# A change to a kernel

A Trainium2 kernel in raw Bass for eight cores. Each change is traced through the code before it is run; then its result is given, and at the end why.

## The reference

~~~python
import jax, jax.numpy as jnp
from jax import lax
import numpy as np
D_MODEL = 2048
BATCH = 4
SEQ = 4096
DEPTH = 1
POOL_WIDTH = D_MODEL // 2
POOL_WINDOWS = (2, 4, 8, 16)
N_POOL_GROUPS = len(POOL_WINDOWS)
POOL_GROUP = POOL_WIDTH // N_POOL_GROUPS
CONV_WIDTH = D_MODEL // 2
CONV_KERNEL = 31
D_FF = ((8 * D_MODEL // 3 + 255) // 256) * 256
N_BRANCHES = 2
IN_WIDTH = POOL_WIDTH + 2 * CONV_WIDTH + N_BRANCHES * D_MODEL
FFN_RESIDUAL_WEIGHT = 0.5
EPS = 1e-6
kernel_name = "gated_pool_conformer_macaron_block"
def rmsnorm(x, g):
    xf = x.astype(jnp.float32)
    y = xf * lax.rsqrt(jnp.mean(xf * xf, axis=-1, keepdims=True) + EPS)
    return (y * g.astype(jnp.float32)).astype(x.dtype)
def layernorm(x, g, b):
    xf = x.astype(jnp.float32)
    mu = jnp.mean(xf, axis=-1, keepdims=True)
    var = jnp.mean(jnp.square(xf - mu), axis=-1, keepdims=True)
    y = (xf - mu) * lax.rsqrt(var + EPS)
    return (y * g.astype(jnp.float32) + b.astype(jnp.float32)).astype(x.dtype)
def swiglu_ffn(h, w_in, w_out):
    gate, up = jnp.split(h @ w_in, 2, axis=-1)
    return (jax.nn.silu(gate) * up) @ w_out
def causal_multiscale_pool(u):
    S = u.shape[1]
    uf = u.astype(jnp.float32)
    cs = jnp.pad(jnp.cumsum(uf, axis=1), ((0, 0), (1, 0), (0, 0)))
    t = jnp.arange(S)
    outs = []
    for g, w in enumerate(POOL_WINDOWS):
        sl = slice(g * POOL_GROUP, (g + 1) * POOL_GROUP)
        lo = jnp.maximum(t + 1 - w, 0)
        window_sum = cs[:, 1:, sl] - jnp.take(cs[:, :, sl], lo, axis=1)
        count = jnp.minimum(t + 1, w).astype(jnp.float32)[None, :, None]
        outs.append(window_sum / count - uf[..., sl])
    return jnp.stack(outs, axis=2).astype(u.dtype)
def causal_depthwise_conv(u, k, b):
    C = u.shape[-1]
    y = lax.conv_general_dilated(
        u, k.reshape(CONV_KERNEL, 1, C).astype(u.dtype),
        window_strides=(1,), padding=[(CONV_KERNEL - 1, 0)],
        dimension_numbers=("NWC", "WIO", "NWC"), feature_group_count=C)
    return y + b
def mixer_block(h, w_in, b_in, pool_w_grp, pool_scale, pool_w_proj,
                conv_dw, conv_b, conv_ln_g, conv_ln_b, conv_w_proj, w_out):
    B, S, _ = h.shape
    z = h @ w_in + b_in
    u_pool = z[..., :POOL_WIDTH]
    u_conv = z[..., POOL_WIDTH:POOL_WIDTH + 2 * CONV_WIDTH]
    g_logits = z[..., POOL_WIDTH + 2 * CONV_WIDTH:]
    pooled = causal_multiscale_pool(u_pool)
    mixed = jnp.einsum("bsgc,gcd->bsgd", pooled, pool_w_grp).reshape(B, S, POOL_WIDTH)
    a = (mixed * pool_scale) @ pool_w_proj
    glu = u_conv[..., :CONV_WIDTH] * jax.nn.sigmoid(u_conv[..., CONV_WIDTH:])
    c = causal_depthwise_conv(glu, conv_dw, conv_b)
    c = jax.nn.silu(layernorm(c, conv_ln_g, conv_ln_b))
    bb = c @ conv_w_proj
    g_a, g_b = jnp.split(g_logits, N_BRANCHES, axis=-1)
    merged = jax.nn.sigmoid(g_a) * a + jax.nn.sigmoid(g_b) * bb
    return merged @ w_out
def setup_inputs(seed: int = 0) -> dict:
    key = jax.random.key(seed)
    ks = jax.random.split(key, 24)
    f32 = jnp.float32
    def nrm(k, shape, fan_in, scale=1.0):
        return (jax.random.normal(k, shape, f32) * (scale * fan_in ** -0.5)).astype(f32)
    def gain(k, shape):
        return (1.0 + 0.02 * jax.random.normal(k, shape, f32)).astype(f32)
    L = DEPTH
    return {
        "x": jax.random.normal(ks[0], (BATCH, SEQ, D_MODEL), f32),
        "ffn1_norm": gain(ks[1], (L, D_MODEL)),
        "ffn1_w_in": nrm(ks[2], (L, D_MODEL, 2 * D_FF), D_MODEL),
        "ffn1_w_out": nrm(ks[3], (L, D_FF, D_MODEL), D_FF),
        "mix_norm": gain(ks[4], (L, D_MODEL)),
        "w_in": nrm(ks[5], (L, D_MODEL, IN_WIDTH), D_MODEL),
        "b_in": (0.02 * jax.random.normal(ks[6], (L, IN_WIDTH), f32)).astype(f32),
        "pool_w_grp": nrm(ks[7], (L, N_POOL_GROUPS, POOL_GROUP, POOL_GROUP), POOL_GROUP),
        "pool_scale": gain(ks[8], (L, POOL_WIDTH)),
        "pool_w_proj": nrm(ks[9], (L, POOL_WIDTH, D_MODEL), POOL_WIDTH),
        "conv_dw": nrm(ks[10], (L, CONV_KERNEL, CONV_WIDTH), CONV_KERNEL),
        "conv_b": (0.02 * jax.random.normal(ks[11], (L, CONV_WIDTH), f32)).astype(f32),
        "conv_ln_g": gain(ks[12], (L, CONV_WIDTH)),
        "conv_ln_b": (0.02 * jax.random.normal(ks[13], (L, CONV_WIDTH), f32)).astype(f32),
        "conv_w_proj": nrm(ks[14], (L, CONV_WIDTH, D_MODEL), CONV_WIDTH),
        "w_out": nrm(ks[15], (L, D_MODEL, D_MODEL), D_MODEL),
        "ffn2_norm": gain(ks[16], (L, D_MODEL)),
        "ffn2_w_in": nrm(ks[17], (L, D_MODEL, 2 * D_FF), D_MODEL),
        "ffn2_w_out": nrm(ks[18], (L, D_FF, D_MODEL), D_FF),
        "final_norm": gain(ks[19], (D_MODEL,)),
    }
def reference(x, ffn1_norm, ffn1_w_in, ffn1_w_out, mix_norm, w_in, b_in,
              pool_w_grp, pool_scale, pool_w_proj, conv_dw, conv_b, conv_ln_g, conv_ln_b,
              conv_w_proj, w_out, ffn2_norm, ffn2_w_in, ffn2_w_out, final_norm):
    for l in range(DEPTH):
        x = x + FFN_RESIDUAL_WEIGHT * swiglu_ffn(rmsnorm(x, ffn1_norm[l]), ffn1_w_in[l], ffn1_w_out[l])
        x = x + mixer_block(rmsnorm(x, mix_norm[l]), w_in[l], b_in[l],
                            pool_w_grp[l], pool_scale[l], pool_w_proj[l],
                            conv_dw[l], conv_b[l], conv_ln_g[l], conv_ln_b[l],
                            conv_w_proj[l], w_out[l])
        x = x + FFN_RESIDUAL_WEIGHT * swiglu_ffn(rmsnorm(x, ffn2_norm[l]), ffn2_w_in[l], ffn2_w_out[l])
    return rmsnorm(x, final_norm)
~~~

## The kernel

This version passes the check below. Parts that the changes do not touch are left out, as marked.

~~~python
from collections import deque
from contextlib import ExitStack
import numpy as np
import concourse.bass as bass
import concourse.mybir as mybir
from concourse.bass_utils import run_bass_kernel_spmd
F32 = mybir.dt.float32
BF16 = mybir.dt.bfloat16
F16 = mybir.dt.float16
AF = mybir.ActivationFunctionType
ALU = mybir.AluOpType
D = 2048
# ... lines 13 to 20 left out
CHUNKS = (7, 7, 8)
CBASE = (0, 14, 28)
POOLW = 1024
CONVW = 1024
# ... lines 25 to 65 left out
class Prog:
# ... lines 67 to 79 left out
    def _deps(self, eng, reads, writes):
        need = {}
        def add(tok):
            if tok is None:
# ... lines 84 to 87 left out
            if need.get(key, 0) < val:
# ... lines 89 to 102 left out
        for key, val in need.items():
            if self.seen[eng].get(key, 0) < val:
# ... lines 105 to 107 left out
    def op(self, eng, fn, reads=(), writes=(), semkey=None, incval=1):
        waits = self._deps(eng, reads, writes)
        key = semkey if semkey is not None else eng
# ... lines 111 to 146 left out
class Weights:
    def __init__(self, P, raw, dr, plan, staged):
# ... lines 149 to 151 left out
        self.after = {}
        self.asked = []
# ... lines 154 to 161 left out
        lo = self.pos + (self.pos % size)
        old = self.ends[self.freed - 1] if self.freed else 0
        return lo + size - old <= 2 * NRAW, lo, size
    def send(self, key):
        name, idx = key
        _, lo, size = self.fits(key)
# ... lines 168 to 174 left out
        if name in self.staged:
            assert self.staged[name][idx].w is not None
            self.P.op(SP, lambda e: e.dma_start(out=dst, in_=src), reads=[self.staged[name][idx]], writes=bufs,
                      semkey=self.semk[SP][h], incval=16)
        else:
            self.P.op(POOL, lambda e: e.dma_start(out=dst, in_=src), reads=self.after.get(len(self.units), ()),
                      writes=bufs, semkey=self.semk[POOL][h], incval=16)
        self.units.append(Unit(dst, bufs))
    def pump(self):
        if self.plan is None:
# ... lines 185 to 187 left out
    def get(self, name, idx):
        n = len(self.asked)
        self.asked.append((name, idx))
        if self.plan is None:
            self.send((name, idx))
        else:
            assert self.plan[n] == (name, idx)
            self.pump()
            assert len(self.units) > n
        return self.units[n]
    def release(self, k=1):
        self.freed += k
        self.pump()
def emit_program(nc, st, dr, plan):
    P = Prog(nc, st)
# ... lines 203 to 219 left out
    def view(lo, shape, dt):
        n = int(np.prod(shape))
        sz = 4 if dt is F32 else 2
        ap = BIG[:, lo // 4:(lo + n * sz) // 4]
        if dt is not F32:
# ... lines 225 to 234 left out
    HA, HB, HC = Half(), Half(), Half()
    HA.i, HA.T, HA.w, HA.np, HA.off = 0, TA, TA // 4, 2, HALO
    HB.i, HB.T, HB.w, HB.np, HB.off = 1, TB, TB // 2, 1, 0
    HC.i, HC.T, HC.w, HC.np, HC.off = 0, TB, TB // 2, 1, 0
    FG = ((0, 2), (2, 4), (4, 6), (6, 7))
    class Forms:
        def __init__(self, name, lo, w, np_):
            self.w = w
            v = view(lo, (8, np_, 7 * w), BF16).rearrange("p k n (f w) -> p k n f w", w=w)
            self.v = [v[:, :, p] for p in range(np_)]
            self.b = [[[region(f"{name}{p}_{k}_{g}", lo + ((k * np_ + p) * 7 + a) * w * 2, (z - a) * w * 2)
                        for g, (a, z) in enumerate(FG)] for k in range(8)] for p in range(np_)]
# ... lines 247 to 250 left out
    HFA = Forms("HFA", XA0, HA.w, 2)
    HIA = Forms("HIA", YA0, HA.w, 2)
    FX = Forms("FX", XB0, HB.w, 1)
    FY = Forms("FY", YB0, HB.w, 1)
# ... lines 255 to 263 left out
    UTA = [Tile4(f"uta{i}", UTA0 + i * 16 * HA.w, HA.w) for i in range(8)]
    UTB = [Tile4(f"utb{i}", UTB0 + i * 16 * HB.w, HB.w) for i in range(4)]
    XTA = [Tile4(f"xta{i}", XA0 + 33792 + i * 16 * HA.w, HA.w) for i in range(4)]
    XTX = [Tile4(f"xtx{i}", XB0 + i * 8192, HB.w) for i in range(7)]
    XTY = Tile4("xty", YB0 + 49152, HB.w)
# ... lines 269 to 280 left out
    THA = Temp("tha", THA0, HA.w)
    THB = Temp("thb", THB0, HB.w)
    class Row:
        def __init__(self, name, lo, n, dt=F32, m=1):
            sz = 4 if dt is F32 else 2
# ... lines 286 to 318 left out
        lo = (XB0 + 33792, YB0)[S]
        mx.MX = view(lo, (8, TB), BF16)
        mx.b_MX = [region(f"mx{S}_{j}", lo + j * TB * 2, TB * 2) for j in range(8)]
        lo = (XB0 + 33792 + 16384, YB0 + 49152)[S]
        mx.PLD = view(lo, (2, TB), BF16)
        mx.b_P = [region(f"pld{S}_{j}", lo + j * TB * 2, TB * 2) for j in range(2)]
        lo = (XB0 + 32768, YB0 + 7168)[S]
        mx.CN = view(lo, (8, TB), BF16)
        mx.b_CN = [region(f"cn{S}_{j}", lo + j * TB * 2, TB * 2) for j in range(8)]
        lo = (XB0, YB0 + 7168 + 16384)[S]
# ... lines 329 to 332 left out
    for n, (p, k) in enumerate((p, k) for p in range(2) for k in range(7 + (p == 0))):
        lo = YA0 + 4224 * n if n < 14 else THA0 + 4 * HA.w
# ... lines 335 to 339 left out
    for a in range(n):
        lo, hi, _ = marks[order[a]]
        for c in range(a + 1, n):
            l2, h2, b2 = marks[order[c]]
            if l2 >= hi:
# ... lines 345 to 350 left out
    W = Weights(P, raw, dr, plan, b_stage)
# ... lines 352 to 371 left out
    state = {"bank": 0, "tmp": 0, "stg": 0, "pe": 0.0, "dve": 0.0, "ut": 0, "mix": 0, "set": 0, "bg": 0.0, "slow": 0.0, "gate": "bg", "begun": False, "ffn": False, "cg2": False}
# ... lines 373 to 383 left out
    def nbank(hold=False):
        i = state["bank"]
        while i in held:
            i = (i + 1) % NBANK
        state["bank"] = (i + 1) % NBANK
# ... lines 389 to 391 left out
    def rot(key, lst):
        i = state[key] % len(lst)
        state[key] += 1
# ... lines 395 to 397 left out
    def vec(cost, fn, reads, writes):
        state["dve"] = max(state["dve"], state["pe"] - 3.0) + cost
# ... lines 400 to 415 left out
    def run_bg():
        while state["dve"] <= state["pe"]:
            for q, gate in ((bg, "bg"), (slow, "slow")):
                if q and state[gate] <= state["pe"]:
                    state["gate"] = gate
# ... lines 421 to 436 left out
    def later(us, fn):
        timed.append((state["pe"] + us, fn))
        timed.sort(key=lambda x: x[0])
    def idle(us):
        state[state["gate"]] = max(state["dve"], state["pe"]) + us
    def run_timed(key=None):
        while timed and (timed[0][0] <= state["pe"] or key in pending):
# ... lines 444 to 454 left out
    def mms(bank, w, pairs, reads, start, stop):
        run_timed()
        d = banks[bank][:, 0:w]
        def fn(e):
            ins = None
            last = len(pairs) - 1
            for i, (a, r) in enumerate(pairs):
                ins = e.matmul(d, a, r, start=(start and i == 0), stop=(stop and i == last), skip_group_check=True)
            return ins
        P.op(PE, fn, reads=reads, writes=[b_bank[bank]])
        state["pe"] += len(pairs) * (w / 2400.0 + 0.0025)
    def bk(bank, w):
        return banks[bank][:, 0:w]
    def ones_sum(rhs, rbufs, bank, w, start, stop):
        P.op(PE, lambda e: e.matmul(bk(bank, w), ONES[:], rhs, start=start, stop=stop),
             reads=rbufs + [b_ONES], writes=[b_bank[bank]])
        state["pe"] += 4 * w / 2400.0
# ... lines 472 to 487 left out
    def stats_later(h, T, us, then=None):
        pending.add(h)
        def fin():
            all_stats(h, T)
            pending.discard(h)
            if then is not None:
# ... lines 494 to 497 left out
    def make_sums(ws, sm, nk, part):
        L = nk * 128
        rq = ws.ap.rearrange("p (q l) -> p q l", q=4)
        rb = ws.bufs
        if part == 0:
            vt(c2(L), sm.d[:, 0:L], rq[:, 0, :], rq[:, 3, :], ALU.add, rb, [sm.b[2]])
        elif part == 1:
# ... lines 505 to 507 left out
    def arm(forms, ws):
        for B in (1, 2, 5, 6):
            mms(B, forms.w, [(ws.ap[:, 0:128], forms.rhs(3, 0, 0))], ws.bufs + [forms.buf(3, 0, 0)], True, True)
    def seven(ws, sm, nk, forms, tiles, nxt, mid=None, first=None, ahead=None):
        L = nk * 128
        w = forms.w
        rawv = ws.ap.rearrange("p (q l) -> p q l", q=4)
        for p in range(len(tiles)):
            lo = 4 * state["set"]
            state["set"] ^= 1
# ... lines 518 to 520 left out
            for step, ((kind, a), f) in enumerate(PRODUCTS):
                if kind == "raw":
                    A, rb = rawv[:, a, :], ws.bufs
                elif kind == "rs":
                    A, rb = sm.rs[:, a, :], sm.b[0:1]
                elif kind == "es":
# ... lines 527 to 533 left out
                cuts = () if first is None or p > 0 and len(first) == 1 else first
                if step == 0:
# ... lines 536 to 538 left out
                    begun = state["begun"]
                    state["begun"] = False
                    if ahead is not None and p == 0:
# ... lines 542 to 546 left out
                        state["begun"] = True
# ... lines 548 to 553 left out
                elif step == 1:
                    act(t[:, 0, :], bk(U, w), AF.Copy, [b_bank[U]], [tb[0]])
                elif step == 2:
# ... lines 557 to 559 left out
                elif step == 4:
# ... lines 561 to 563 left out
                elif step == 6:
# ... lines 565 to 569 left out
                if mid is not None:
                    mid(step, p)
                if nxt is not None and p == len(tiles) - 1 and step in (2, 4, 6):
# ... lines 573 to 576 left out
    def make_forms(forms, k, p, th=None):
        v, b = forms.v[p], forms.b[p][k]
        w = forms.w
        s = v[:, k, 0:2, :]
        x, bx = (v[:, k, 4:6, :], b[2]) if th is None else (th.t, th.b)
        vt(c2(2 * w), v[:, k, 2:4, :], x[:, ::-1, :], s, ALU.subtract, [b[0], bx], [b[1]])
        vt(c2(w), v[:, k, 6, :], v[:, k, 0, :], v[:, k, 1, :], ALU.add, [b[0]], [b[3]])
        vt(c2(2 * w), v[:, k, 4:6, :], s, x, ALU.add, [b[0], bx], [b[2]])
    def late_all():
        while late:
            late.popleft()()
    class Ffn:
        def __init__(self, nm, h, hf, hid, src, dst, un=False):
            self.un = un
            self.hold = {}
            win, self.h, self.hf, self.hid = nm + "_w_in", h, hf, hid
            self.src, self.dst = src, dst
            A = h is HA
            self.sm = SMA if A else SMB
            self.th = THA if A else THB
            self.ut = UTA if A else UTB
            self.n = 0
            self.sets = []
            for c, np_ in enumerate(CHUNKS):
                for i in range(np_):
                    for gu in range(2):
                        self.sets.append((win, 2 * (CBASE[c] // 2 + i) + gu, 8))
                for m in range(8):
                    self.sets.append((nm + "_o16", c * 8 + m, np_))
            self.slot = {}
            self.stop = None
            self.follow = None
            self.first = None
        def fetch(self, n):
            if n < len(self.sets) and n not in self.slot:
                name, idx, nk = self.sets[n]
                self.slot[n] = W.get(name, idx)
        def next_sums(self, part):
            n = self.n + 1
            if n == len(self.sets) and self.follow is not None:
                self.follow.sums(part)
            if n >= len(self.sets) or n == self.stop:
                return
            self.fetch(n)
            make_sums(self.slot[n], self.sm, self.sets[n][2], part)
        def sums(self, part):
            n = self.n
            self.fetch(n)
            make_sums(self.slot[n], self.sm, self.sets[n][2], part)
        def first_sums(self):
            for part in range(3):
                self.sums(part)
        def run_set(self, forms, tiles, mid=None, first=None, ahead=False):
            n = self.n
            if ahead and len(tiles) == 1:
                self.fetch(n + 1)
            unit = self.slot[n + (len(tiles) == 1)] if ahead else None
            seven(self.slot[n], self.sm, self.sets[n][2], forms, tiles, self.next_sums, mid, first, unit)
            self.n += 1
# ... lines 636 to 642 stand in the diff
                self.arm()
            for i in range(lo, CHUNKS[c] if hi is None else hi):
                while c == 0 and i in (2, 3) and len(each) > 8 * h.np * (3 - i):
                    each.popleft()()
                tg = [rot("ut", ut) for _ in range(h.np)]
                wait = {}
                def scale(p, t):
                    rs = RS[h.i][:, p * 2 * w:(p + 1) * 2 * w]
                    vt(c1(4 * w), t.rows(), t.rows(), rs.unsqueeze(1).to_broadcast([128, 2, 2 * w]), ALU.mult,
                       t.b + [b_RS[h.i]], t.b)
                def silu(t):
                    late.append(lambda: act(t.t[:, 1:3, :], t.t[:, 1:3, :], AF.Silu, t.b[1:3], t.b[1:3]))
                    late.append(lambda: act(t.t[:, 0::3, :], t.t[:, 0::3, :], AF.Silu, t.b[0::3], t.b[0::3]))
                def gate_mid(step, p, tg=tg, wait=wait):
                    if step == 6:
                        wait[p] = p in self.hold
                    if step == 6 and not wait[p]:
                        if self.un:
                            scale(p, tg[p])
                        silu(tg[p])
# ... lines 663 to 668 stand in the diff
                    g, u, th = tg[p], tu[p], self.th
                    if part == 0:
                        vs(c1(2 * w), th.t, u.t[:, 1:3, :], 0.5, g.t[:, 1:3, :], ALU.mult, ALU.mult,
                           u.b[1:3] + g.b[1:3], [th.b])
                    else:
                        vs(c1(2 * w), self.hid.v[p][:, i, 0:2, :], u.t[:, 0::3, :], 0.5, g.t[:, 0::3, :],
                           ALU.mult, ALU.mult, u.b[0::3] + g.b[0::3], [self.hid.b[p][i][0]])
                        make_forms(self.hid, i, p, th)
                def up_mid(step, p, tg=tg, product=product, wait=wait):
                    if wait[p]:
                        if step == 6:
                            self.hold.get(p, each).extend(
                                [lambda: None, lambda: scale(p, tg[p]), lambda: None,
                                 lambda: (silu(tg[p]), late_all()), lambda: None, lambda: scale(p, tg[p]),
                                 lambda: product(p, 0), lambda: product(p, 1)])
                    elif step == 3 and self.un:
                        scale(p, tg[p])
                    elif step == 4 or step == 6:
                        product(p, step // 2 - 2)
                self.run_set(self.hf, tu, up_mid)
                stage()
            while len(to_stage) % 8:
                stage()
            late_all()
        def xrows(self, nm, m, p):
# ... lines 694 to 722 stand in the diff
                    dma(ap, t.rows(), t.b, db, t.sem)
# ... lines 724 to 731 stand in the diff
                def plus_x(p, m=m, tc=tc, xm=xm):
                    t, x = tc[p], xm[p]
                    vt(c1(4 * w), t.rows(), t.rows(), x.rows(), ALU.add, t.b + x.b, t.b)
                def fin(p, m=m, tc=tc, xm=xm):
                    t, x = tc[p], xm[p]
                    work = [lambda: square(p, 0, m, t, x)]
                    if un is not None:
                        more = [lambda a=a: gain(p, a, m, t) for a in range(2)]
                        work = work + more if m < 7 else more + work
                    late4.extend(work)
                def gain(p, a, m, t):
                    k = m + 8 * a
                    H, b_H = ((HPA, b_HPA), (HPB, b_HPB))[h.i]
                    act(H[:, k, p * 2 * w:(p + 1) * 2 * w], t.rows()[:, a, :], AF.Copy,
                        t.b[2 * a:2 * a + 2] + [b_CST], [b_H[k]], scale=cst(un + k))
                def square(p, early, m, t, x):
                    qs, order = (slice(1, 3), slice(None, None, -1)) if early else (slice(0, 4, 3), slice(None))
                    bt, bx = t.b[qs], x.b[qs]
                    act(x.t[:, qs, :], t.t[:, qs, :], AF.Square, bt, bx)
                    rs = RS[h.i][:, p * 2 * w:(p + 1) * 2 * w].rearrange("q (n w) -> q n w", w=w)[:, order, :]
                    if m == 0 and early:
                        vec(c2(2 * w), lambda e: e.tensor_copy(out=rs, in_=x.t[:, qs, :]), bx, [b_RS[h.i]])
                    elif m < 7 or early or homes is None:
                        vt(c1(2 * w), rs, rs, x.t[:, qs, :], ALU.add, bx + [b_RS[h.i]], [b_RS[h.i]])
                def mid(step, p, fin=fin, plus_x=plus_x, m=m, tc=tc, xm=xm):
                    if full and step == 3 and p == np_ - 1 and m < 7:
                        for q in range(np_):
                            load_x(m + 1, q)
                    if step == 4 and xts:
                        plus_x(p)
                        if plus and m < 7:
                            load_x(m + 1, p)
                    if step == 5 and full:
                        late4.append(lambda: square(p, 1, m, tc[p], xm[p]))
                    if step == 6:
                        if full:
                            fin(p)
                        if homes is None:
                            put(m, p, tc[p])
                self.run_set(self.hid, tc, mid, [(0, np_n - 1)] if m == 0 else None, m == 0)
# ... lines 772 to 778 stand in the diff
        th = THA if forms is HFA else THB
        v, b = forms.v[p], forms.b[p][k]
        for kk, half, out, ob in ((0, 0, v[:, k, 0, :], b[0]), (1, 1, v[:, k, 1, :], b[0]),
                                  (0, 1, th.t[:, 0, :], th.b), (1, 0, th.t[:, 1, :], th.b)):
            vs(c1(w), out, rows[kk][:, half * w:(half + 1) * w], cst(cg + k + 8 * kk),
               RS[h][:, t0 + half * w:t0 + (half + 1) * w], ALU.mult, ALU.mult,
               rbufs + [b_RS[h], b_CST], [ob])
        make_forms(forms, k, p, th)
    def pair_rows(nm, h, k):
        return dr[nm + "AB"[h]].rearrange("q (a m) t -> q a m t", a=2)[:, :, k, :]
    def pair_load(nm, h, k, tiles):
        r = tiles[k % 2]
        dma(r.t, pair_rows(nm, h, k), [b_D[nm][h][k + 8 * a][p] for a in range(2) for p in range(2)], [r.b], r.sem)
    def prep_stats(nm, h):
        def use(k):
            r = ROWP[k % 2]
            act(r.t, r.t, AF.Square, [r.b], [r.b])
            for a in range(2):
                rs, x = RS[h][:, 0:TB], r.t[:, a, :]
                if k == 0 and a == 0:
                    vec(c2(TB), lambda e, x=x, rs=rs: e.tensor_copy(out=rs, in_=x), [r.b], [b_RS[h]])
                else:
                    vt(c1(TB), rs, rs, x, ALU.add, [r.b, b_RS[h]], [b_RS[h]])
        for k in range(10):
            def step(k=k):
                if k >= 2:
                    use(k - 2)
                if k < 8:
                    pair_load(nm, h, k, ROWP)
                idle(8.0)
            bg.append(step)
        bg.append(lambda: idle(6.0))
        bg.append(lambda: all_stats(h, TB))
    def prep_forms(nm, h, cg, forms, tiles=None, pace=0.0):
        tiles = tiles or ROWP
        for k in range(10):
            def step(k=k):
                if k >= 2:
                    r = tiles[(k - 2) % 2]
                    norm_forms(forms, k - 2, 0, [r.t[:, 0, :], r.t[:, 1, :]], [r.b], cg, h)
                if k < 8:
                    pair_load(nm, h, k, tiles)
                idle(4.0 if k < 2 and not pace else pace)
            bg.append(step)
    LNV = ((CG.t[:, 0:TB], CG.b, CG.sem), (CC.t, CC.b, CC.sem))
    def conv_bg(S):
        cur = {}
        def load(j):
            t = CG2[S] if state["ffn"] and cur.get(j - 1) is CG else CG
            cur[j] = t
            state["cg2"] = max(state["cg2"], t is not CG)
            bufs = [b_GD[0][j]] + ([b_GD[1][j]] if S else [])
            if S == 0:
                dma(t.t, dr["GD0"][j], bufs, [t.b], t.sem)
            else:
                dma(t.t[:, 0:HALO], dr["GD0"][j][:, TB:TA], bufs, [t.b], t.sem)
                dma(t.t[:, HALO:HALO + TB], dr["GD1"][j], bufs, [t.b], t.sem)
        def tap(j, t):
# ... lines 837 to 841 left out
            if t == 6 and j < 7 and state["ffn"]:
# ... lines 843 to 866 left out
        def leave(g):
            if g is not CG:
                state["cg2"] = False
        def square_add(c, cb, sq, sb_):
# ... lines 871 to 877 left out
            def first():
                add(mu, b_RS[S], c, cb)
                idle(2.0)
            def second():
                act(sq, c, AF.Square, [cb], [sb_])
# ... lines 883 to 921 left out
        def last():
# ... lines 923 to 925 left out
        return ready, last
    def ln_bg(S):
# ... lines 928 to 945 left out
        def steps(j):
# ... lines 947 to 951 left out
            todo.appendleft(lambda: after(j))
            idle(3.0)
        def after(j):
# ... lines 955 to 965 left out
    def proj(ws, m, h, hb, t0, w, nk=NKD, kw=128):
        bank = nbank()
        mms(bank, w, [(ws.ap[:, k * kw + m * 128:k * kw + (m + 1) * 128], h[:, k, t0:t0 + w]) for k in range(nk)],
            ws.bufs + list(hb[0:nk]), True, True)
        return bank
    def ntmp():
        return rot("tmp", TMPS[state["mix"]])
# ... lines 973 to 976 left out
    def sig(bank, w, S, t0, c, un, out=None, ob=None):
        src, sbf = mul_rs(bank, w, S, t0) if un else (bk(bank, w), b_bank[bank])
        if out is None and un:
            out, ob = src, sbf
        elif out is None:
# ... lines 982 to 985 left out
    def mix_a(S, un, F, hook=None):
        state["mix"] = S + 1
# ... lines 988 to 996 left out
        for j in range(8):
# ... lines 998 to 1000 left out
            def gate(bank, s, j=j, ts=ts):
                t0, w = gs[s]
                ts[s] = sig(bank, w, S, t0, C_BIN + 16 + j, un)
            def value(bank, s, j=j, go=go, ts=ts):
                t0, w = gs[s]
                src, sbf = mul_rs(bank, w, S, t0) if un else (bk(bank, w), b_bank[bank])
# ... lines 1007 to 1009 left out
            for unit, fn in (((POOLW + CONVW) // 128 + j, gate), (POOLW // 128 + j, value)):
                ws = W.get("w_in", unit)
                first = j == 0 and fn is gate
                bks = [nbank(True) for _ in gs] if first else []
                for s in range(len(bks)):
                    t0, w = gs[s]
                    mms(bks[s], w, [(ws.ap[:, k * 128:(k + 1) * 128], H[:, k, t0:t0 + w]) for k in early],
                        ws.bufs + [b_H[k] for k in early], True, False)
                for s in range(len(gs)):
                    t0, w = gs[s]
                    if first:
                        bank = bks[s]
                        held.discard(bank)
                        mms(bank, w, [(ws.ap[:, k * 128:(k + 1) * 128], H[:, k, t0:t0 + w]) for k in (7, 15)],
                            ws.bufs + [b_H[7], b_H[15]], False, True)
                    else:
                        bank = proj(ws, 0, H, b_H, t0, w)
                    evac(S, bank, lambda fn=fn, bank=bank, s=s: fn(bank, s))
                    run_bg()
                W.release()
            if deferred:
                run_timed(S)
            dma(dr[f"GD{S}"][j], go.t[:, lo:lo + T], [go.b], [b_GD[S][j]], go.sem)
            conv_ready(j)
        def pool_items(gi, m):
            w = 2 << gi
            src = UU
            for step in range(gi + 1):
                sh = 1 << step
                dst = PT[step % 2]
                a = 2 * sh - 1
                paced.append(lambda src=src, dst=dst, sh=sh, a=a: vt(
                    c1(HALO + TB), dst.t[:, a:HALO + TB], src.t[:, a:HALO + TB], src.t[:, a - sh:HALO + TB - sh],
                    ALU.add, [src.b], [dst.b]))
                src = dst
            lo = 16 if S == 0 else 0
            if S == 0:
                paced.append(lambda src=src: vt(
                    0.2, src.t[:, 32:48], src.t[:, 32:48], CST[:, C_INVC + gi * 16:C_INVC + (gi + 1) * 16], ALU.mult,
                    [src.b, b_CST], [src.b]))
                paced.append(lambda src=src: vt(
                    0.2, mx.PLD[:, m, 0:16], src.t[:, 32:48], UU.t[:, 32:48], ALU.subtract, [src.b, UU.b], [mx.b_P[m]]))
            paced.append(lambda src=src: vs(
                c1(TB), mx.PLD[:, m, lo:TB], src.t[:, HALO + lo:HALO + TB], 1.0 / w, UU.t[:, HALO + lo:HALO + TB],
                ALU.mult, ALU.subtract, [src.b, UU.b], [mx.b_P[m]]))
        def pace(n):
            while paced and n:
                paced.popleft()()
                n -= 1
        def u_block(b, m):
            j = 2 * b + m
            wu = W.get("w_in", j)
            lo = 0 if S == 0 else HALO
            if S == 1:
                act(UU.t[:, 16:32], UH[:, j, :], AF.Copy, [b_UH[j]], [UU.b])
                P.op(POOL, lambda e: e.memset(UU.t[:, 0:16], 0.0), writes=[UU.b])
            for t0, w in gs:
                bank = proj(wu, 0, H, b_H, t0, w)
                src, sbf = mul_rs(bank, w, S, t0) if un else (bk(bank, w), b_bank[bank])
                act(UU.t[:, lo + t0:lo + t0 + w], src, AF.Identity, [sbf, b_CST], [UU.b], bias=cst(C_BIN + j))
                run_bg()
            W.release()
            if S == 0:
                act(UH[:, j, :], UU.t[:, TA - 16:TA], AF.Copy, [UU.b], [b_UH[j]])
                vec(0.2, lambda e: e.tensor_scalar(out=UU.t[:, 0:HALO], in0=UU.t[:, 0:HALO], scalar1=cst(C_MASK),
                                                   scalar2=None, op0=ALU.mult), [UU.b, b_CST], [UU.b])
            pool_items(b, m)
        def store(st_, nm, bufs, j):
            dma(dr[nm][S, j], st_.t, [st_.b], [bufs[S][j]], st_.sem)
        def gate_m(j, left):
            ws = W.get("w_in", (POOLW + 2 * CONVW + D) // 128 + j)
            st_ = rot("stg", STG)
            for t0, r0 in rg:
                bank = proj(ws, 0, H, b_H, t0, 512)
                sig(bank, 512, S, t0, C_BIN + 40 + j, un, st_.t[:, r0:r0 + 512], st_.b)
                pace((len(paced) + left - 1) // left)
                left -= 1
# ... lines 1087 to 1107 stand in the diff
        for cb in range(8):
            gates = {}
            for j in (2 * cb, 2 * cb + 1):
                wg = W.get("w_in", (POOLW + 2 * CONVW) // 128 + j)
                for t0, r0 in rg:
                    bank = proj(wg, 0, H, b_H, t0, 512)
# ... lines 1114 to 1119 stand in the diff
            for m in range(2):
                j = 2 * cb + m
                st_ = rot("stg", STG)
                for t0, r0 in rg:
                    bank = proj(wp, m, mx.MX, mx.b_MX, r0, 512, 8, 256)
                    g, gb = gates[j, r0]
                    vt(c1(512), st_.t[:, r0:r0 + 512], bk(bank, 512), g, ALU.mult, [b_bank[bank], gb], [st_.b])
                    run_bg()
                store(st_, "MD", b_MD, j)
            W.release()
        return conv_last
    def load_cn():
        mx = MXS[1]
        for q in range(4):
            dma(mx.CN[:, 2 * q:2 * q + 2, :], dr["CN"][:, 2 * q:2 * q + 2, :], b_CND[2 * q:2 * q + 2],
                mx.b_CN[2 * q:2 * q + 2], s_cn[q])
    def mix_b(S):
        state["mix"] = 0
        mx = MXS[S]
        off = (HALO, 0)[S]
        x1 = dr["X1" + "AB"[S]]
        def staged(j):
            out = []
            for q, (nm, bufs) in enumerate((("SD", b_SD), ("MD", b_MD))):
                t = STGB[(2 * j + q) % 6]
                dma(t.t, dr[nm][S, j], [bufs[S][j]], [t.b], t.sem)
                out.append(t)
            return out
        live = {j: staged(j) for j in range(2)}
        for cb in range(8):
            ws = W.get("conv_w_proj", cb)
            for m in range(2):
                j = 2 * cb + m
                if j + 2 < NKD:
                    live[j + 2] = staged(j + 2)
                sg, ma = live.pop(j)
                for s in range(2):
                    sl = slice(s * 512, (s + 1) * 512)
                    bank = proj(ws, m, mx.CN, mx.b_CN, s * 512, 512, 8, 256)
                    t = ntmp()
                    vt(c1(512), t.t, bk(bank, 512), sg.t[:, sl], ALU.mult, [b_bank[bank], sg.b], [t.b])
                    vt(c1(512), mx.MG[:, j, sl], t.t, ma.t[:, sl], ALU.add, [t.b, ma.b], [mx.b_MG[j][s]])
                    run_bg()
            W.release()
        def load(j):
            t = MR[j % 4]
            dma(t.t, x1[:, j, off:off + TB], b_D["X1"][S][j], [t.b], t.sem)
            return t
        rows = {j: load(j) for j in range(2)}
        for j in range(NKD):
            ws = W.get("w_out", j)
            if j + 2 < NKD:
                rows[j + 2] = load(j + 2)
            r = rows.pop(j)
            bks = [nbank(True) for _ in range(2)]
            cuts = [(0, NKD - 2), (NKD - 2, NKD)] if j == 0 else [(0, NKD)]
            for lo, hi in cuts:
                for s in range(2):
                    sl = slice(s * 512, (s + 1) * 512)
                    mms(bks[s], 512, [(ws.ap[:, k * 128:(k + 1) * 128], mx.MG[:, k, sl]) for k in range(lo, hi)],
                        ws.bufs + [mx.b_MG[k][s] for k in range(lo, hi)], lo == 0, hi == NKD)
                    if hi < NKD:
# ... lines 1182 to 1185 left out
            W.release()
# ... lines 1187 to 1239 left out
    for p in range(2):
        for k in range(8):
            src = pair_rows("x", 0, k)[:, :, p * 528:(p + 1) * 528]
            if X0[p, k] is None:
# ... lines 1244 to 1249 left out
    F = Ffn("ffn1", HA, HFA, HIA, "x", "X1", un=True)
    W.after = {1: b_X0[0, 6], 2: b_X0[1, 4]}
    F.fetch(0)
    def start_forms(p, k):
        w = HA.w
# ... lines 1255 to 1266 left out
        else:
            vt(c1(528), rs, rs, x, ALU.add, [b, b_RS[0]], [b_RS[0]])
    for k in range(8):
        start_forms(0, k)
    F.first_sums()
    start_forms(1, 0)
    F.first = [(k, k + 1) for k in range(7)]
    each.extend([lambda k=k: start_forms(1, k) for k in range(1, 8)])
    F.hold = {0: [], 1: []}
    def known(p, then=()):
        sum_up(0, [(p * 528 + s * 264, 264) for s in range(2)])
        held_back = F.hold.pop(p)
        n = max(len(then), len(held_back) + 4)
        a = list(then) + [lambda: None] * (n - len(then))
        b = [lambda: None] * 4 + held_back + [lambda: None] * (n - 4 - len(held_back))
        each.extendleft([lambda x=x, y=y: (x(), y()) for x, y in zip(a, b)][::-1])
    squares = [[lambda k=k, a=a, p=p: start_square(p, k, a) for k in range(8) for a in range(2)] for p in range(2)]
    gap = [lambda: None] * 4
    each.extend(squares[0] + gap)
    each.append(lambda: known(0, squares[1] + gap))
    each.append(lambda: known(1))
    state["pe"] = state["dve"]
    for c in range(3):
        F.chunk_in(c)
        F.chunk_out(c, un=C_N2)
    stats_later(0, TA, 4.0)
    prep_stats("x", 1)
    prep_forms("x", 1, C_N1, FY)
    F = Ffn("ffn1", HB, FY, FX, "x", "X1")
    conv_last = mix_a(0, True, F)
    flush(bg)
    inline[0] = state["ffn"] = True
    conv_last()
    for c in range(3):
        state["ffn"] = c < 2
        F.chunk_in(c)
        F.chunk_out(c, un=C_N2)
    flush(bg)
    stats_later(1, TB, 10.0)
    ln_bg(0)
    def between():
        need_cn(0)
        mix_b(0)
        stats_later(0, TB, 30.0, lambda: prep_forms("X2", 0, C_N3, FX))
    F = Ffn("ffn2", HC, FX, FY, "X2", "X2")
    conv_last = mix_a(1, True, F, between)
    flush(bg)
    inline[1] = state["ffn"] = True
    conv_last()
    ln_bg(1)
    for c in range(2):
        F.chunk_in(c)
        F.chunk_out(c)
    need_cn(1)
    load_cn()
    F.stop = F.n + 2
    F.chunk_in(2, 0, 1)
    mix_b(1)
# ... lines 1325 to 1346 stand in the diff
        ones_sum(RS[1][:, sl], [b_RS[1]], bank, 512, True, False)
    for (sl, q, _), bank in zip(halves, bks):
        ones_sum(last.t[:, q, :], [last.b[q]], bank, 512, False, True)
    for (sl, q, b), bank in zip(halves, bks):
        act(RS[1][:, sl], bk(bank, 512), AF.Sqrt, [b_bank[bank], b_CST], [b], bias=cst(C_EPS))
        vec(512 * 6 / 960.0, lambda e, sl=sl: e.reciprocal(out=RS[1][:, sl], in_=RS[1][:, sl]), [b], [b])
    b_half = [b for _, _, b in halves]
    for m in range(8):
        for a in range(2):
            t = homes[m]
            rows, bt = t.rows()[:, a, :], t.b[2 * a:2 * a + 2]
            k = m + 8 * a
            vs(c1(TB), rows, rows, cst(C_NF + k), RS[1][:, 0:TB], ALU.mult, ALU.mult, bt + b_half + [b_CST], bt)
            dma(dr["outB"][:, k, :], rows, bt, b_D["out"][1][k], t.sem)
    P.wait_for(SP, [b for h in b_D["out"] for row in h for b in row])
    if plan is not None:
        P.emit_all()
    return W.asked
SHAPES = {
    "ffn1_w_in": (44, 4096), "ffn2_w_in": (44, 4096), "w_in": (INW // 128, 2048), "w_out": (16, 2048),
    "pool_w_grp": (4, 512), "pool_w_proj": (8, 2048), "conv_w_proj": (8, 2048),
}
def build_nc(plan):
    nc = bass.Bass("TRN2", target_bir_lowering=False)
    dr = {}
    def din(name, shape):
        dr[name] = nc.dram_tensor(name, list(shape), F32, kind="ExternalInput").ap()
    def dint(name, shape, dt=F32):
        dr[name] = nc.dram_tensor(name, list(shape), dt, kind="Internal").ap()
    din("xA", (128, NKD, TA))
    din("xB", (128, NKD, TB))
    din("cst", (128, NCST))
    for nm, (n, c) in SHAPES.items():
        din(nm, (n, 128, c))
    for nm in ("ffn1_w_out", "ffn2_w_out"):
        parts = []
        for c, np_ in enumerate(CHUNKS):
            din(f"{nm}{c}", (8, 128, 4 * np_ * 128))
            parts += [dr[f"{nm}{c}"][m] for m in range(8)]
        dr[nm] = parts
        dr[nm[0:4] + "_o16"] = []
        for c, np_ in enumerate(CHUNKS):
            t = nc.dram_tensor(f"{nm[0:4]}_o16_{c}", [8, 128, 4 * np_ * 128], F16, kind="Internal").ap()
            dr[nm[0:4] + "_o16"] += [t[m] for m in range(8)]
    dint("X1A", (128, NKD, TA))
    dint("X1B", (128, NKD, TB))
    dint("X2A", (128, NKD, TB))
    dint("X2B", (128, NKD, TB))
    dint("GD0", (8, 128, TA))
    dint("GD1", (8, 128, TB))
    dint("CD", (2, 8, 128, TB))
    dint("CN", (128, 8, TB), BF16)
    for nm in ("SD", "MD"):
        dint(nm, (2, NKD, 128, TB), BF16)
    for h in "AB":
        dr["out" + h] = nc.dram_tensor("out" + h, [128, NKD, TB], F32, kind="ExternalOutput").ap()
    with ExitStack() as st:
        asked = emit_program(nc, st, dr, plan)
    return nc, asked
def pack_consts(inp, hf):
    c = np.zeros((128, NCST), np.float32)
# ... lines 1408 to 1423 left out
    for gi in range(4):
        w = 2 << gi
        for t in range(16):
            c[:, C_INVC + gi * 16 + t] = 1.0 / (w if hf else min(t + 1, w))
    return c
def quads(w, kpairs, mpairs):
# ... lines 1430 to 1432 left out
    out = np.empty((len(mpairs), 128, 4, len(kpairs), 128), np.float32)
# ... lines 1434 to 1437 left out
def make_in_maps(inp):
    x = np.asarray(inp["x"], np.float32)
    shared = {}
    half = [(k, k + HK) for k in range(HK)]
    for nm in ("ffn1", "ffn2"):
        win = np.asarray(inp[nm + "_w_in"], np.float32).reshape(D, 2 * DFF)
        wout = np.asarray(inp[nm + "_w_out"], np.float32).reshape(DFF, D)
        mp = []
        for c, np_ in enumerate(CHUNKS):
            jp = [(CBASE[c] + i, CBASE[c] + np_ + i) for i in range(np_)]
# ... lines 1448 to 1451 left out
    def plain(w, K, M, n):
        w = np.asarray(w, np.float32).reshape(K // 128, 128, M // n, n)
        return np.ascontiguousarray(w.transpose(2, 1, 0, 3)).reshape(M // n, 128, -1)
# ... lines 1455 to 1458 left out
    g = np.asarray(inp["pool_w_grp"], np.float32).reshape(4, 2, 128, 256)
    shared["pool_w_grp"] = np.ascontiguousarray(g.transpose(0, 2, 1, 3)).reshape(4, 128, 512)
    small = {k: np.asarray(v, np.float32) for k, v in inp.items()
# ... lines 1462 to 1465 left out
    for c in range(8):
# ... lines 1467 to 1469 left out
        halo = x[b, t0 - HALO:t0, :] if hf else np.zeros((HALO, D), np.float32)
        xs = np.concatenate([halo, xs]).reshape(HALO + 2 * TB, NKD, 128).transpose(2, 1, 0)
        m = {"xA": np.ascontiguousarray(xs[:, :, 0:TA]), "xB": np.ascontiguousarray(xs[:, :, TA:]), "cst": csts[hf]}
# ... lines 1473 to 1476 left out
def unpack(res, c):
    hf = c % 2
    y = np.concatenate([res[n].transpose(2, 1, 0).reshape(TB, D) for n in OUTS])
    return y, slice(hf * 2 * TB, (hf + 1) * 2 * TB)
_NC_CACHE = {}
def kernel(**inputs):
# ... lines 1483 to 1488 left out
    out = np.empty((BATCH, SEQ, D), np.float32)
# ... lines 1490 to 1493 left out
~~~

## The check

Each version is built for the chip and then run in the instruction-level simulator with its race detector on. The run must end, and the outputs must be finite and agree with the reference within bounds. A version can fail by a data race, a semaphore race, a deadlock, NaN or inf, wrong values, a read of memory that it has not written, or a refusal by the build. The simulator fills memory that was never written with NaN and refuses most reads of bytes that still belong to an earlier tile.

## Change 1, to the kernel above

~~~diff
--- before.py
+++ after.py
@@ -636,7 +636,7 @@
             W.release()
         def arm(self):
             arm(self.hf, self.slot[self.n])
-        def chunk_in(self, c, lo=0, hi=None):
+        def chunk_in(self, c, lo=0, hi=None, homes=None, stats=True):
             h, ut = self.h, self.ut
             w = h.w
             if c == 0:
@@ -663,6 +663,8 @@
                 self.run_set(self.hf, tg, gate_mid, self.first)
                 self.first = None
                 tu = [rot("ut", ut) for _ in range(h.np)]
+                if i == CHUNKS[c] - 1:
+                    self.before_out(c, homes, stats)
                 while i == 7 and state["cg2"]:
                     slow.popleft()()
                 def product(p, part, i=i, tg=tg, tu=tu):
@@ -694,29 +696,31 @@
             h = self.h
             d = dr[nm + "AB"[h.i]].rearrange("q (a m) t -> q a m t", a=2)
             return d[:, :, m, p * 2 * h.w:(p + 1) * 2 * h.w], [b_D[nm][h.i][m + 8 * a][p] for a in range(2)]
-        def chunk_out(self, c, un=None, homes=None, stats=True):
-            h, ut = self.h, self.ut
-            w, np_ = h.w, h.np
+        def before_out(self, c, homes=None, stats=True):
+            h, ut, np_ = self.h, self.ut, self.h.np
             full = c == len(CHUNKS) - 1 and stats
             plus = c == 0 and self.src != self.dst
-            np_n = CHUNKS[c]
-            g = [ut[i * np_:(i + 1) * np_] for i in range(4)]
-            xts, cts = [], [g[i] for i in (2, 3, 0, 1)]
-            after = 2
+            n0 = state["ut"] // np_ % 4
+            g = [ut[i % 4 * np_:(i % 4 + 1) * np_] for i in range(n0, n0 + 4)]
+            xts, cts, after = [], g, n0
             if homes is not None:
-                cts, xts = [[t] for t in homes], [[t] for t in ut[1:4]]
-            elif full and h is HA:
-                xts, cts = [XTA[0:2], XTA[2:4], g[3]], g[0:3]
+                cts, xts = [[t] for t in homes], [t for t in g if t[0] not in homes]
             elif full:
-                xts, cts = [[XTY], g[3]], g[0:3]
+                xts, cts = [g[0]] + ([XTA[0:2], XTA[2:4]] if h is HA else [[XTY]]), g[1:4]
             elif plus:
-                xts, cts, after = [g[3]], [g[2], g[0], g[1]], 1
-            elif c == 2:
-                cts, after = g, 0
+                xts, cts, after = g[0:1], g[1:4], n0 + 3
             def load_x(m, p):
                 t = xts[m % len(xts)][p]
                 ap, db = self.xrows(self.src if plus else self.dst, m, p)
                 dma(t.rows(), ap, db, t.b, t.sem)
+            for p in range(np_ if xts else 0):
+                load_x(0, p)
+            self.out = full, plus, cts, xts, after, load_x
+        def chunk_out(self, c, un=None, homes=None):
+            h, ut = self.h, self.ut
+            w, np_ = h.w, h.np
+            np_n = CHUNKS[c]
+            full, plus, cts, xts, after, load_x = self.out
             def put(m, p, t):
                 ap, db = self.xrows(self.dst, m, p)
                 if full or plus:
@@ -724,8 +728,6 @@
                 else:
                     P.op(POOL, lambda e: e.dma_start(out=ap, in_=t.rows(), accum_op=ALU.add),
                          reads=t.b, writes=db, semkey=t.sem2, incval=16)
-            for p in range(np_ if xts else 0):
-                load_x(0, p)
             for m in range(8):
                 tc = cts[m % len(cts)]
                 xm = xts[m % len(xts)] if xts else None
@@ -772,7 +774,8 @@
             for q in (late, late4):
                 while q:
                     q.popleft()()
-            state["ut"] = after * np_
+            state["ut"] = after % 4 * np_
+            return xts
     def norm_forms(forms, k, p, rows, rbufs, cg, h):
         w = forms.w
         t0 = p * 2 * w
@@ -1087,21 +1090,23 @@
                 run_bg()
             W.release()
             store(st_, "SD", b_SD, j)
-        def grp(gi, ws):
+        def grp(gi):
+            ws = W.get("pool_w_grp", gi)
             for m in range(2):
                 j = 2 * gi + m
                 for _, r0 in rg:
                     bank = proj(ws, m, mx.PLD, mx.b_P, r0, 512, 2, 256)
                     act(mx.MX[:, j, r0:r0 + 512], bk(bank, 512), AF.Copy, [b_bank[bank], b_CST], [mx.b_MX[j]],
                         scale=cst(C_PSC + j))
+            W.release()
             run_bg()
         for b in range(4):
             for m in range(2):
                 u_block(b, m)
+                if m == 0 and b > 0:
+                    grp(b - 1)
                 for q in range(2):
                     gate_m(4 * b + 2 * m + q, 4 - 2 * q)
-            grp(b, W.get("pool_w_grp", b))
-            W.release()
         if hook is not None:
             hook()
             state["mix"] = S + 1
@@ -1114,6 +1119,8 @@
                     gates[j, r0] = sig(bank, 512, S, t0, C_BIN + 24 + j, un)
                     run_bg()
                 W.release()
+            if cb == 0:
+                grp(3)
             wp = W.get("pool_w_proj", cb)
             if cb == 7:
                 F.first_sums()
@@ -1325,22 +1332,22 @@
     stats_later(1, TB, 30.0)
     F.first_sums()
     F.arm()
-    F.chunk_in(2, 1)
+    F.chunk_in(2, 1, stats=False)
     run_timed(1)
     prep_forms("X2", 1, C_N3, FX, ROWX, 5.0)
     F.follow = Ffn("ffn2", HB, FX, FY, "X2", "X2")
-    F.chunk_out(2, stats=False)
+    F.chunk_out(2)
     flush(bg)
     final_bg(0)
     F = F.follow
     for c in range(3):
-        F.chunk_in(c)
         homes = XTX + [UTB[0]] if c == 2 else None
+        F.chunk_in(c, homes=homes)
         if c == 2:
             act(CNT.t[:, 0:1], cst(C_EPS), AF.Sqrt, [b_CST], [CNT.b])
-        F.chunk_out(c, homes=homes)
+        x_tiles = F.chunk_out(c, homes=homes)
     flush(bg)
-    last = UTB[1 + 7 % 3]
+    last = x_tiles[7 % 3][0]
     halves = [(slice(0, 512), 0, Buf("rs0")), (slice(512, 1024), 3, Buf("rs1"))]
     bks = [nbank(True) for _ in halves]
     for (sl, q, _), bank in zip(halves, bks):
~~~

### Trace

1. The diff in order.
 - `chunk_in` takes `homes, stats`.
 - On the last `i`, after `tu` is rotated and before the up set, it calls `before_out`.
 - `before_out` picks the `ut` groups from the rotation position `n0` and issues `load_x(0, p)` early. `chunk_out` takes the choice from `self.out`, drops its own first load, sets `state["ut"] = after % 4 * np_` and returns `xts`.
 - `grp` now gets and releases its own weight. `grp(b - 1)` runs after `u_block(b, 0)`, and `grp(3)` runs inside `cb == 0`, after the hook.
 - At the tail, `stats=False` and `homes` move to `chunk_in`, and `last` becomes `x_tiles[7 % 3][0]`.

2. Group arithmetic. UTA has 8 tiles with np 2 and UTB has 4 with np 1, so each has four groups.
 - HA: chunk 0 makes 14 rotations from 0, so n0=2 and g = groups 2,3,0,1. Last `tg`=0 and `tu`=1, which are g[2] and g[3].
 - Plus gives after=5, so ut=2 (group 1). Chunk 1: 1+14 gives n0=3, ut=6. Chunk 2: 3+16 gives n0=3, ut=6.
 - HB starts at ut 6 (group 2): n0=0, after 3; then n0=1; then n0=1.
 - HC: 1+14 gives 3, then 1; chunk 2, split 1+7 iterations, gives 1.
 - ffn2 HB: 3, 1, 1.
 In every case g[0] and g[1] are the gate and up tiles of iteration i-1.

3. Can the early load into g[0] overwrite tiles that a later-emitted instruction still needs? Iteration i-1's readers of `tg` are `silu`, `scale` and `product`. `product` is emitted in `up_mid` at steps 4 and 6 of i-1, before this load. The exception is the held path, whose products sit in `each`. `while c == 0 and i in (2, 3) and len(each) > 8 * h.np * (3 - i)` has bound 0 at i=3, so `each` is empty long before i=6. The current products use g[2] and g[3]. The load does `dma(t.rows(), ap, db, t.b, t.sem)` with `t.b` as writes, so `_deps` sees the earlier accesses.

4. Can an early load land on live forms? XTY sits at YB0+49152, 8192 bytes. FY's k=7 slab starts at YB0+50176, so XTY covers the end of k=6 and all of k=7. For ffn1 HB, FY is `hf`, which the last up set still reads. XTA lies likewise inside HFA. The new list is `xts, cts = [g[0]] + (...)`, so m=0 goes to g[0]. XTA/XTY are first loaded by `load_x(m + 1, q)` at step 3 of m=0, after the up set is emitted. This ordering is what makes the early load safe.

5. Source rows. Plus reads the input x. Full reads `self.dst`, which the accumulating DMAs of chunk 1 wrote. `xrows` returns the same `b_D` entries that `put` declares as writes, so the load takes a dependency on them. The Trainium skill's DMA page says a DMA reading what an earlier one wrote needs that DMA's completion semaphore; the declared buffers ask for it. The bodies of `dma` and `_deps` are partly left out, but these calls have the old form.

6. Semaphore reuse on `t.sem`: could a new load's increment meet an old wait? A UT tile's earlier DMA on that semaphore was followed by compute writes to the tile in chunk_in, which depend on that DMA. The new load depends on those writes or their readers, so the two DMAs do not overlap.

7. Tile cycling in `chunk_out`. Plus: x in g[0], c in g[1:4], reloaded after `plus_x` reads it. Full HB: two x groups, three c groups. Neither set contains the other's tiles. Plain: four c groups, after=n0, so the next chunk restarts at a group used for m=4. These reuses pass through `t.b`.

8. `while i == 7 and state["cg2"]` now runs after `before_out`. CG2's address is left out. `before_out` loads only a UTB group at that point, one the FFN was already rotating through while CG2 was live, so the swap adds no overlap.

9. Homes. n0=1 gives g = UTB[1], [2], [3], [0]; the filter removes UTB[0], leaving three. m=7 uses xts[1] = UTB[2], and `last` is `x_tiles[1][0]`, the same tile. The omitted `RS` addition at m=7 leaves rows 0 and 3 of that tile, which `ones_sum(last.t[:, q, :]...)` reads. UTB[0] as home is written only at m=7, after `late_all()`.

10. HC: `chunk_in(2, 0, 1)` runs only i=0, so `before_out` is skipped; `chunk_in(2, 1, stats=False)` reaches i=7 and sets `self.out` with full False. `chunk_out(2)` therefore accumulates as before. No call still passes `stats` to `chunk_out`.

11. `grp(b - 1)` after `u_block(b, 0)`: has PLD been overwritten? `u_block` only appends `pool_items` to `paced`; the PLD writes are popped in `gate_m`, after `grp`. Were the old ones all emitted? With two `rg` entries (`gate_m` is called with left 4, then 2), pacing uses left 4,3 then 2,1; at left=1 the whole remainder is popped. So both PLD rows of b-1 are complete, and the next writes follow the matmuls' reads through `b_P`.

12. `grp(3)` now follows `hook()`. For S=1, PLD is at YB0+49152..53248 and must survive `mix_b(0)`. CN of S=0 is at XB0+32768 and its MG, by the printed `lo`, at XB0. STGB, MR and TMPS[0] have left-out addresses, but `mix_b(1)` uses the same tiles while FX is live `hf` and FY holds hid k=0 (0..7168), CN (7168..23552) and MG (23552..56320), which covers PLD's range. Tiles valid there cannot lie over PLD. ROWP serves `prep_forms` into both FY and FX, so it likely fits neither area. The background LN is queued in `bg` ahead of `mix_a(1)`, before PLD is first written.

13. Is MX complete before use? `grp(3)` writes MX[6] and MX[7] before `wp` is fetched, and `proj(wp, ...)` reads `mx.b_MX`. Four gates are live across `grp(3)`. Were they in PSUM, then with its four banks taken as well, those of `proj(wp, ...)` could recycle theirs. But `vt(..., bk(bank, 512), g, ...)` already has a PSUM input and, as the Trainium skill's PSUM page says, a second one reads as zeros; so the gates of the passing code are in SBUF. `grp` takes no `ntmp`.

14. Weights: each `grp` gets one unit and releases it while no older unit is outstanding, so first-in-first-out freeing holds. The plan is taken from the same code's `asked`. At cb=0 `wg` is released before `grp(3)`, and `wp` follows.

15. Deadlock: the added waits point only to earlier-emitted operations, so no cycle appears in program order.

16. Weighing: no fault was found. The riskiest new access is the early load at the last `i`, closed by `xts, cts = [g[0]] + ...` and the emitted products of i-1. The next is PLD living across the hook, closed by the address argument of step 12. The forecast is a pass, with residual doubt from left-out tile addresses.

Verdict before the run: it passes the check (chance of passing: 87 in 100).

### Result

The version passed the check.

## Why change 1 passed

A near version gave wrong values:

~~~text
output 0 (4, 4096, 2048): relative error 5.244e-01 (under 2e-2 is asked for); farthest at (2, 3516, 38): 2.6031835079193115 for -4.01746129989624
~~~

From that version to this one:

~~~diff
--- before.py
+++ after.py
@@ -701,17 +701,13 @@
             full = c == len(CHUNKS) - 1 and stats
             plus = c == 0 and self.src != self.dst
-            g = [ut[i * np_:(i + 1) * np_] for i in range(4)]
-            xts, cts = [], [g[i] for i in (2, 3, 0, 1)]
-            after = 2
+            n0 = state["ut"] // np_ % 4
+            g = [ut[i % 4 * np_:(i % 4 + 1) * np_] for i in range(n0, n0 + 4)]
+            xts, cts, after = [], g, n0
             if homes is not None:
-                cts, xts = [[t] for t in homes], g[1:4]
-            elif full and h is HA:
-                xts, cts = [g[1], XTA[0:2], XTA[2:4]], [g[0], g[2], g[3]]
+                cts, xts = [[t] for t in homes], [t for t in g if t[0] not in homes]
             elif full:
-                xts, cts = [g[1], [XTY]], [g[0], g[2], g[3]]
+                xts, cts = [g[0]] + ([XTA[0:2], XTA[2:4]] if h is HA else [[XTY]]), g[1:4]
             elif plus:
-                xts, cts, after = [g[3]], [g[2], g[0], g[1]], 1
-            elif c == 2:
-                cts, after = g, 0
+                xts, cts, after = g[0:1], g[1:4], n0 + 3
             def load_x(m, p):
                 t = xts[m % len(xts)][p]
@@ -779,5 +775,6 @@
                 while q:
                     q.popleft()()
-            state["ut"] = after * np_
+            state["ut"] = after % 4 * np_
+            return xts
     def norm_forms(forms, k, p, rows, rbufs, cg, h):
         w = forms.w
@@ -1349,7 +1346,7 @@
         if c == 2:
             act(CNT.t[:, 0:1], cst(C_EPS), AF.Sqrt, [b_CST], [CNT.b])
-        F.chunk_out(c, homes=homes)
+        x_tiles = F.chunk_out(c, homes=homes)
     flush(bg)
-    last = UTB[1 + 7 % 3]
+    last = x_tiles[7 % 3][0]
     halves = [(slice(0, 512), 0, Buf("rs0")), (slice(512, 1024), 3, Buf("rs1"))]
     bks = [nbank(True) for _ in halves]
~~~

The weak point is the x load that `before_out` now issues ahead of the last up set. Its target must be neither that iteration's gate tile nor its up tile. `n0 = state["ut"] // np_ % 4` is taken after `tu` is rotated, so g[2] and g[3] are the current pair. The load goes to g[0], the previous gate tile, whose `product` calls are already emitted.

The near version had fixed groups. In ffn1 chunk 2 both halves start at group 2. Sixteen rotations end with `tg` in group 0 and `tu` in group 1, and `xts = [g[1], ...]` names group 1. The load is emitted first. The up set's `act(t[:, 0, :], ...)` and its later steps then overwrite the tile, and `plus_x` at m=0 adds up-projection values instead of the x rows. Declared dependencies order the two writers, so the values are finite and no race appears. By the same count, the `homes` branch lost its first load in ffn2 chunk 2.

m=0 holds rows k=0 and k=8. The message's farthest element is feature 38, in k=0, which fits; that this is the pair at fault is likely, as the message names no tile. The deciding rule comes from the code: emission order fixes what the tile holds. The earlier kernel loaded only in `chunk_out`, after the up set.

The trace in hindsight. Step 2 decided it: recounted, n0 is 2, 3, 3 for HA, 0, 1, 1 for HB, 3, 1, 1 for HC and 3, 1, 1 for the ffn2 HB pass, always with the current pair in g[2] and g[3]. Step 3 added that iteration i-1's products are already emitted, and step 4 that XTA and XTY wait until m=0.

Step 8 (address of CG2), step 11 (two `rg` entries), step 12 (place of MG and of the staging tiles) and step 13 (gates in SBUF) rested on left-out lines or inference. The pass settles those doubts for the simulator only; a chip run is not run.

To carry over. When a load into a rotating tile is moved ahead of code that still takes tiles from the same rotation, compute the rotation index at the new place for every caller and chunk, and check that no later-emitted write hits that tile before the load's reader; declared dependencies order the two writers but do not save the loaded data.
